# A change to a kernel

A Trainium2 kernel in raw Bass. Each change is traced through the code before it is run; then its result is given, and at the end why.

## The inputs

From the reference program:

~~~python
D_MODEL = 1024
BATCH = 1
SEQ = 512
DEPTH = 1
DEC_BATCH = 8
DEC_SEQ = 1
PAST_LEN = 4096
PAGE_SIZE = 128
A_WIDTH = D_MODEL
A_GROUPS = 8
A_GROUP_DIM = A_WIDTH // A_GROUPS
A_CHUNK = 128
B_DK = 128
B_DV = 128
B_HEADS = D_MODEL // B_DV
B_QK = B_HEADS * B_DK
B_V = B_HEADS * B_DV
C_QKV = 2 * B_QK + B_V
B_CONV = 4
B_CHUNK = 64
N_MEM = 256
M_HEADS = 4
M_HEAD_DIM = D_MODEL // M_HEADS
M_Q = M_HEADS * M_HEAD_DIM
N_GROUPS = 4
EXP_PER_GROUP = 8
N_EXPERTS = N_GROUPS * EXP_PER_GROUP
TOP_K = 2
D_EXPERT = 512
EPS = 1e-6
PROJ_SIZES = (A_WIDTH, A_WIDTH, C_QKV, B_V, B_HEADS, B_HEADS, M_Q, 3 * D_MODEL)
PROJ_WIDTH = 2 * A_WIDTH + C_QKV + B_V + 2 * B_HEADS + M_Q + 3 * D_MODEL
kernel_name = 'hybrid_gmlp_gdn_memxattn_hiermoe_step'
F32 = jnp.float32
~~~

The reference program's inputs, by name, type and shape:

~~~text
x_prompt: float32 [1, 512, 1024]
x_sample: float32 [8, 1, 1024]
mem_prompt: float32 [1, 256, 1024]
cache_mem_k: float32 [1, 8, 256, 4, 256]
cache_mem_v: float32 [1, 8, 256, 4, 256]
state_gdn: float32 [1, 8, 8, 128, 128]
state_conv: float32 [1, 8, 3, 3072]
norm_mix: float32 [1, 1024]
w_in: float32 [1, 1024, 10256]
b_gate: float32 [1, 3072]
w_s: float32 [1, 8, 128, 128]
b_s: float32 [1, 8, 128]
norm_a_v: float32 [1, 1024]
w_conv: float32 [1, 4, 3072]
a_log: float32 [1, 8]
dt_bias: float32 [1, 8]
norm_gdn_out: float32 [1, 128]
norm_mem: float32 [1, 1024]
w_mem_kv: float32 [1, 1024, 2048]
w_o: float32 [1, 1024, 1024]
norm_ffn: float32 [1, 1024]
w_router_group: float32 [1, 1024, 4]
b_router_group: float32 [1, 4]
w_router_expert: float32 [1, 1024, 32]
b_router_expert: float32 [1, 32]
w_exp_gate: float32 [1, 4, 8, 1024, 512]
w_exp_up: float32 [1, 4, 8, 1024, 512]
w_exp_down: float32 [1, 4, 8, 512, 1024]
norm_final: float32 [1024]
~~~

## The kernel

This version passes the check below. Parts that the changes do not touch are left out, as marked.

~~~python
from contextlib import ExitStack
import numpy as np
import concourse.bass as bass
from concourse import mybir
F32 = mybir.dt.float32
F32R = mybir.dt.float32r
BF16 = mybir.dt.bfloat16
I32 = mybir.dt.int32
ALU = mybir.AluOpType
ACT = mybir.ActivationFunctionType
AX = mybir.AxisListType
D = 1024
SEQ = 512
NS = 8
T = SEQ + NS
HALF = T // 2
KD = D // 128
NM = 256
NH = 8
MH = 4
CH = 128
NCH = SEQ // CH
BLK = 256
NG, EPG = 4, 8
NE = NG * EPG
DE = 512
CAP = 64
TT, NT = 104, 5
EPS = 1e-6
NPAIR = NE // 2
SC = 2 * KD
BLOCKS = [("av", 4), ("au", 4), ("mk", 4), ("mv", 4), ("ga", 4), ("qm", 4), ("gb", 4), ("z", 4),
          ("gc", 4), ("qkv", 12), ("wo", 4)]
BLOCK_KIND = [name for name, n in BLOCKS for _ in range(n)]
FIRST_BLOCK = {name: BLOCK_KIND.index(name) for name, _ in BLOCKS}
NBLK = len(BLOCK_KIND)
WO_BLOCK = FIRST_BLOCK["wo"]
WO_TILE = 2 * WO_BLOCK
# ... lines 39 to 79 left out
def make_schedule():
    after = {}
# ... lines 82 to 106 left out
    out = [("x_sumsq",)]
    for j in range(WO_TILE):
        out.append(("tile", j))
# ... lines 110 to 120 stand in the diff
for _e in SCHEDULE:
    _k = {"s_score": ("s_score",), "s_value": ("s_value",), "l2_sum": ("l2_sum",)}.get(_e[0], _e)
    if _e[0] in ("x_sumsq", "m_sumsq", "a_sumsq", "a_turn", "a_mix", "ba", "cumsum", "s_score", "s_cols",
                 "s_value", "s_back", "l2_sum", "l2_spread", "l2_s", "p_score", "p_turn", "p_value", "sd_bcast", "sd_state", "sd_ktok",
                 "sd_utok", "sd_outer") and _k not in SIDE:
        SIDE[_k] = len(SIDE)
NO_SIDE_MM = (("s_score",), ("s_value",), ("l2_sum",))
SIDE_MM = {_e: 1 + sum(SIDE[_f] < SIDE[_e] and _f not in NO_SIDE_MM for _f in SIDE) for _e in SIDE}
# ... lines 129 to 133 left out
def build_step(nc, a, o):
    ctx = ExitStack()
    with ctx:
        def sem(name):
            return ctx.enter_context(nc.semaphore(name))
# ... lines 139 to 141 left out
        at = 0
# ... lines 143 to 148 left out
        def place(name, shape, region, off=0, dt=F32):
            return nc.alloc_sbuf_tensor_at(name, shape, dt, offset=base + 4 * (words[region] + off))
# ... lines 151 to 159 left out
        rstd = fixed("rstd", [128, T])
# ... lines 161 to 181 left out
        def param(name, i=None, n=1):
            x, y = PARAM[name]
            return params[:, x:y] if i is None else params[:, x + i:x + i + n]
        x_in = place("x_in", [128, KD, T], "RA")
        x_sq = place("x_sq", [128, KD, T], "RA", 8 * T)
# ... lines 187 to 201 left out
        mem_h = place("mem_h", [128, KD, NM], "M", 0, F32R)
        mem_l = place("mem_l", [128, KD, NM], "M", 2048, F32R)
# ... lines 204 to 208 left out
        h2 = place("h2", [128, KD, T], "ZG")
        ht_h = place("ht_h", [128, KD, T], "HT", 0, F32R)
        ht_l = place("ht_l", [128, KD, T], "HT", 8 * T, F32R)
        dl = [[place(f"dl{h}_{n}", [128, 4, 128], "HT", (11 * h + n) * 512) for n in range(11)]
              for h in range(2)]
        h2p = [place(f"h2p{i}", [TT, NT, D], "HT", i * NT * D // 2, BF16) for i in range(3)]
        h2r = [place(f"h2r{i}", [TT, D], "HT", 3 * NT * D // 2 + i * D) for i in range(2)]
        y_hi = place("y_hi", [128, D], "HT", 3 * NT * D // 2 + 2 * D, F32R)
        y_lo = place("y_lo", [128, D], "HT", 3 * NT * D // 2 + 3 * D, F32R)
        mem = place("mem", [128, KD, NM], "CQ")
# ... lines 219 to 227 left out
        mk = place("mk", [128, KD, NM], "MKV")
# ... lines 229 to 237 left out
        w_r_h = place("w_r_h", [128, KD, NG + NE], "MKV", 288, F32R)
        w_r_l = place("w_r_l", [128, KD, NG + NE], "MKV", 576, F32R)
        raw = [place(f"raw{i}", [128, KD, BLK], "RAW", 2048 * i) for i in range(2)]
        w_h = [place(f"w_h{i}", [128, KD, BLK], "SPL", 4096 * i, F32R) for i in range(2)]
        w_l = [place(f"w_l{i}", [128, KD, BLK], "SPL", 4096 * i + 2048, F32R) for i in range(2)]
        k_tok = place("k_tok", [NS, NH, 128], "RAW")
# ... lines 244 to 249 stand in the diff
        e_down = [place("e_down0", [128, DE // 128, D], "RA", 8192), place("e_down1", [128, DE // 128, D], "RAW", 8192)]
        moe_at = [0]
# ... lines 252 to 268 left out
        rank = moe_buf("rank", [TT, NT, NE + 2])
# ... lines 270 to 286 left out
        fill = moe_z("fill", [1, 8])
        pp = [ctx.enter_context(nc.psum_tensor(f"pp{i}", [128, 2, 512], F32)) for i in range(4)]
        side = pp[3]
# ... lines 290 to 296 stand in the diff
        psum_free = [sem(f"psum_free{i}") for i in range(3)]
        tile_act = sem("tile_act")
        sq_ready, rstd_ready = sem("sq_ready"), sem("rstd_ready")
        h_norm, h_hi, h_lo = sem("h_norm"), sem("h_hi"), sem("h_lo")
        side_mm, side_free = sem("side_mm"), sem("side_free")
# ... lines 302 to 329 left out
        x1_ready = sem("x1_ready")
        router_mm, ht_mm, ht_hi, ht_lo = sem("router_mm"), sem("ht_mm"), sem("ht_hi"), sem("ht_lo")
# ... lines 332 to 334 left out
        ed_loaded = [sem(f"ed_loaded{i}") for i in range(2)]
        sc_free = sem("sc_free")
        sel_ready, pair_w_ready, gather_mm, xt_ready = (sem(n) for n in ("sel_ready", "pair_w_ready",
                                                                         "gather_mm", "xt_ready"))
        slot_w_ready, y_hi_ready = sem("slot_w_ready"), sem("y_hi_ready")
# ... lines 340 to 346 stand in the diff
        act_chain = sem("act_chain")
        QKV_DONE = 2 * NBLK
# ... lines 349 to 357 left out
        def out_of_psum(eng, j):
            eng.wait_ge(psum_free[j % 3], j // 3 + 1)
        @block.sync
        def _(sp):
# ... lines 362 to 366 left out
            def load_kv(n):
                if n >= 4:
                    sp.wait_ge(kv_used, n - 3)
                src = a["cache_k"][n] if n < NS else a["cache_v"][n - NS]
                sp.dma_start(kv_ring[:, n % 4, :], src).then_inc(kv_loaded[n % 4], 16)
            def pair(w, e, n):
                return a[w][bass.ds(e, n)].rearrange("o p (k n) -> p o k n", o=n, n=DE if w != "w_down" else D)
            def load_pair(e, used=None):
# ... lines 375 to 392 stand in the diff
            sp.dma_start(ws_t[:], a["ws_t"].rearrange("p (k n) -> p k n", k=NH)).then_inc(ws_loaded, 16)
            sp.dma_start(bs_row[:], a["bs"].rearrange("p (k n) -> p k n", k=NH)).then_inc(ws_loaded, 16)
            for ev in SCHEDULE:
                if ev[0] == "tile":
# ... lines 397 to 404 left out
                    if j == 31:
                        for i in range(29, 32):
                            out_of_psum(sp, i)
                        sp.dma_start(o["mk"].rearrange("p (k n) -> p k n", k=KD), mk[:]).then_inc(out_mem, 16)
# ... lines 409 to 417 left out
                    if j == QKV_TILE - 1:
                        sp.wait_ge(side_free, SIDE[("p_value", MH - 1)] + 1)
# ... lines 420 to 459 left out
            rounds = sp.value_load(n_rounds[0:1, 0:1], min_val=1, max_val=9)
# ... lines 461 to 474 left out
        def _(pe):
            mm = nc.tensor.matmul
            def begin(ev):
                n = SIDE[ev]
                if n:
                    pe.wait_ge(side_free, n)
# ... lines 481 to 488 left out
            def tile(j):
# ... lines 490 to 495 left out
                if j >= WO_TILE + 3:
                    pe.wait_ge(x1_ready, j - WO_TILE - 2)
# ... lines 498 to 504 stand in the diff
                    for k in range(KD):
                        for m_, w_ in ((mem_h, w_h), (mem_h, w_l), (mem_l, w_h)):
                            last = mm(ps[:, 0, 0:BLK], m_[:, k, ms], w_[s][:, k, :],
                                      start=(n == 0), stop=(n == 3 * KD - 1))
                            n += 1
                    last.then_inc(tile_mm, 1)
                    return
                cs = slice(i * 128, (i + 1) * 128)
                if what == "mk":
                    moving = [(ps[:, 0, 0:NM], slice(0, NM))]
                    xh, xl = mem_h, mem_l
                else:
# ... lines 517 to 522 stand in the diff
                                      start=(k == 0 and q == 0), stop=(k == KD - 1 and q == 2))
                last.then_inc(tile_mm, 1)
            def delta(c):
# ... lines 526 to 534 left out
                def four(hh, out, lhs, rhs):
                    for u in range(4):
                        last = mm(out[:, u, :], lhs(4 * hh + u, u), rhs(4 * hh + u, u), start=True, stop=True)
                    return last
# ... lines 539 to 576 left out
                if c == 0:
                    pe.wait_ge(side_free, len(SIDE))
                    for i in range(3):
                        pe.wait_ge(psum_free[i], WO_TILE // 3)
# ... lines 581 to 588 left out
                for l in range(6):
                    def m_t(hh):
# ... lines 591 to 594 left out
                        return four(hh, bank[hh][2], lambda h, u: dl[hh][1][:, u, :],
                                    lambda h, u: dl[hh][2][:, u, :])
                    def t_x(hh):
# ... lines 598 to 605 stand in the diff
                    each(f"tx{l}", t_x)
                def wk(hh):
                    wd(hh, "tu5")
                    wa(hh, "vb")
                    return four(hh, bank[hh][3], lambda h, u: dl[hh][5][:, u, :],
                                lambda h, u: dl[hh][3][:, u, :])
# ... lines 612 to 662 left out
            def experts(n, j):
# ... lines 664 to 687 left out
                for t in range(NT):
                    one = sel[j][:, t, :, :].rearrange("p a n -> p (a n)")
                    dst = pp[2][:, 0, t * TT:(t + 1) * TT] if t < 4 else pp[2][:, 1, 0:TT]
# ... lines 691 to 710 left out
            for ev in SCHEDULE:
# ... lines 712 to 801 left out
                elif e == "p_score":
                    begin(ev)
                    h = ev[1]
                    for c in range(NCH):
                        dst = side[:, c // 2, (c % 2) * NM:(c % 2 + 1) * NM]
# ... lines 807 to 864 left out
                elif e in ("sd_ktok", "sd_utok"):
                    begin(ev)
                    if e == "sd_utok":
                        pe.wait_ge(sd_u, 1)
                    for h in range(NH):
                        src = s_u[:, h, :] if e == "sd_utok" else qkv[:, NH + h, SEQ:T]
                        last = nc.tensor.transpose(side[0:NS, h // 4, (h % 4) * 128:(h % 4 + 1) * 128], src,
# ... lines 872 to 883 stand in the diff
                    delta(ev[1])
                elif e == "o_sum":
                    for hh in range(2):
                        pe.wait_ge(delta_dve[hh], dve_at(hh, NCH - 1, "s"))
                    for h in range(NH):
                        pe.wait_ge(on_sq, h + 1)
                        for hf in range(2):
                            last = mm(pp[0][0:16, hf, 0:HALF], const("pick")[:, 15 - h:31 - h],
# ... lines 892 to 902 left out
                elif e == "f_sumsq":
                    pe.wait_ge(x1_ready, 8)
                    sum_rows(pp[3], h2, sq_ready, 16, T).then_inc(fin_mm, 1)
                elif e == "router":
                    pe.wait_ge(wr_split, 1)
                    pe.wait_ge(h_lo, 32)
                    for t in range(NT):
# ... lines 910 to 922 stand in the diff
                            last = nc.tensor.transpose(
                                pp[1 + t % 3][0:TT, k // 4, (k % 4) * 128:(k % 4 + 1) * 128],
                                h2[:, k, t * TT:(t + 1) * TT], const("ident"))
                        last.then_inc(ht_mm, 1)
                elif e == "rank":
# ... lines 928 to 937 left out
                elif e == "moe":
                    pe.wait_ge(ht_lo, NT)
                    pe.wait_ge(rounds_set, 1)
                    rounds = pe.value_load(n_rounds[0:1, 0:1], min_val=1, max_val=9)
# ... lines 942 to 946 left out
                    pe.wait_ge(y_out, rounds * NPAIR + 1)
# ... lines 948 to 951 left out
        def _(act):
# ... lines 953 to 958 left out
            def split_hi(b):
                act.wait_ge(raw_loaded[b % 2], 16 * (b // 2 + 1))
                if b >= 2:
                    act.wait_ge(tile_mm, 2 * (b - 1))
                fn(w_h[b % 2][:], raw[b % 2][:], ACT.Copy).then_inc(hi_ready, 1)
            def squares(dst, src, done):
                for k in range(KD):
# ... lines 966 to 971 stand in the diff
                what, t = kind(j)
                b = j // 2
                if j % 2 == 0 and b + 1 < (WO_BLOCK if b < WO_BLOCK else NBLK) and b + 1 != WO_BLOCK + 1:
# ... lines 975 to 978 left out
                if what in ("av", "au"):
                    act.wait_ge(tile_mm, j + 1)
                    dst = av if what == "av" else au
                    fn(whole(dst[:, t, :]), ps, ACT.Gelu_apprx_tanh).then_inc(psum_free[j % 3], 1)
                elif what in ("ga", "gc"):
                    act.wait_ge(tile_mm, j + 1)
                    fn(ps, ps, ACT.Sigmoid, bias=param("b_gate", t + (16 if what == "gc" else 0)))\
                        .then_inc(tile_act, 1)
                elif what == "gb":
                    act.wait_ge(tile_mm, j + 1)
                    fn(whole(zg[:, t, :]), ps, ACT.Sigmoid, bias=param("b_gate", t + 8))\
                        .then_inc(psum_free[j % 3], 1)
                elif what == "z":
                    act.wait_ge(tile_mm, j + 1)
                    fn(ps, ps, ACT.Silu).then_inc(tile_act, 1)
                elif what == "qkv":
                    act.wait_ge(tile_mm, j + 1)
# ... lines 996 to 1001 left out
                    fn(whole(xpad[t % 2][:, 3:3 + T]), ps, ACT.Copy).then_inc(conv_copy, 1)
                    if t >= 2:
                        act.wait_ge(conv_silu, t - 1)
                    fn(whole(cacc[t % 2][:, :]), ps, ACT.Copy, scale=param("w_conv", 4 * t + 3))\
                        .then_inc(psum_free[j % 3], 1)
# ... lines 1007 to 1020 stand in the diff
                    for k in range(KD):
                        act.wait_ge(h_norm, k + 1)
                        fn(ht_h[:, k, :], x_in[:, k, :], ACT.Copy).then_inc(h_hi, 1)
                elif e == "m_sumsq":
                    act.wait_ge(mem_loaded, 16)
                    squares(mem_sq, mem, sq_ready)
                    act.wait_ge(side_mm, SIDE_MM[ev])
                    root_mean(side, D, NM).then_inc(side_free, 1)
                    for k in range(KD):
                        act.wait_ge(h_norm, 8 + k + 1)
                        fn(mem_h[:, k, :], mem[:, k, :], ACT.Copy).then_inc(h_hi, 1)
                elif e == "a_sumsq":
                    act.wait_ge(side_mm, SIDE_MM[ev])
                    root_mean(side, D, T).then_inc(side_free, 1)
                elif e == "a_turn":
                    act.wait_ge(side_mm, SIDE_MM[ev])
                    fn(av_tok[:, ev[1], :].rearrange("p (a n) -> p a n", a=2), side[:], ACT.Copy)\
                        .then_inc(side_free, 1)
                elif e == "ba":
                    act.wait_ge(wba_loaded, 16)
                    fn(w_ba_h[:], w_ba[:], ACT.Copy).then_inc(wba_hi, 1)
# ... lines 1042 to 1095 left out
                elif e == "delta":
# ... lines 1097 to 1117 left out
                    for hh in range(2):
                        wp(hh, "turn_u")
                        fn(dl[hh][2][:], bank[hh][2], ACT.Copy).then_inc(delta_act[hh], 1)
                    for hh in range(2):
                        wp(hh, "wk")
                        fn(dl[hh][9][:], bank[hh][3], ACT.Copy, scale=-1.0).then_inc(delta_act[hh], 1)
                    for hh in range(2):
                        wp(hh, "uu")
                        fn(dl[hh][10][:], bank[hh][0], ACT.Copy).then_inc(delta_act[hh], 1)
                elif e == "o_sum":
                    for hh in range(2):
                        act.wait_ge(delta_dve[hh], dve_at(hh, NCH - 1, "s"))
                        act.wait_ge(delta_pe[hh], pe_at(hh, NCH - 1, "ss"))
                    act.wait_ge(sd_o, 1)
                    for h in range(NH):
                        if h >= 4:
                            act.wait_ge(on_mm, h - 3)
                        fn(osq[h % 4][:], qkv[:, h, :], ACT.Square).then_inc(on_sq, 1)
                    act.wait_ge(on_mm, NH)
# ... lines 1137 to 1146 stand in the diff
                    act.wait_ge(wr_loaded, 16)
                    fn(w_r_h[:], w_r[:], ACT.Copy).then_inc(wr_hi, 1)
                elif e == "f_sumsq":
                    for k in range(KD):
                        act.wait_ge(x1_ready, k + 1)
                        fn(h2[:, k, :], x1[:, k, :], ACT.Square).then_inc(sq_ready, 1)
                    act.wait_ge(fin_mm, 1)
# ... lines 1154 to 1172 stand in the diff
                    def tokens(n):
                        act.wait_ge(gather_mm, n + 1)
                        fn(xt[:].rearrange("p (a k) n -> p a (k n)", a=2), pp[0][:], ACT.Copy).then_inc(xt_ready, 1)
                    tokens(0)
                    with act.Fori(0, rounds) as r:
                        with act.Fori(0, NPAIR // 2) as p:
                            for j in range(2):
                                n = (r * (NPAIR // 2) + p) * 2 + j
# ... lines 1181 to 1184 left out
                                fn(sel_t[j][:, 4 * TT:T], pp[2][:, 1, 0:TT], ACT.Copy).then_inc(selt_out, 1)
                                tokens(n + 1)
                                act.wait_ge(at_mm, n + 1)
                                fn(act_t[:].rearrange("p a n -> p (a n)"), pp[1][:, 0, :], ACT.Copy)\
                                    .then_inc(at_out, 1)
                                act.wait_ge(slot_w_ready, n + 1)
                                for hf in range(2):
                                    act.wait_ge(y_mm, n * 2 + hf + 1)
                                    fn(y_hi[:, hf * 512:(hf + 1) * 512], pp[2][:, hf, :], ACT.Copy,
# ... lines 1194 to 1200 stand in the diff
        @block.gpsimd
        def _(pool):
            tt = nc.gpsimd.tensor_tensor
            pool.wait_ge(const_in, 32)
            for ev in SCHEDULE:
# ... lines 1206 to 1232 left out
                elif e == "x_sumsq":
                    pool.wait_ge(ws_loaded, 32)
                    tt(ws_t[:], ws_t[:], const("triu").rearrange("p (o n) -> p o n", o=1)
                       .to_broadcast([128, NH, CH]), ALU.mult).then_inc(ws_masked, 1)
                elif e == "ba":
                    pool.wait_ge(wba_hi, 1)
                    tt(w_ba_l[:], w_ba[:], w_ba_h[:].bitcast(F32), ALU.subtract).then_inc(wba_split, 1)
                elif e == "sd_outer":
                    h = ev[1]
                    if h == 0:
                        pool.wait_ge(side_free, SIDE[("sd_state",)] + 1)
                    tt(s0[:, h, :, :], s0[:, h, :, :], s_bc[:, 1, :, h:h + 1].to_broadcast([128, NS, 128]),
                       ALU.mult).then_inc(sd_dec, 1)
                elif e == "m_split":
                    pool.wait_ge(wr_hi, 1)
                    tt(w_r_l[:], w_r[:], w_r_h[:].bitcast(F32), ALU.subtract).then_inc(wr_split, 1)
        @block.vector
        def _(dve):
            tt = nc.vector.tensor_tensor
            ts_ = nc.vector.tensor_scalar
            stt = nc.vector.scalar_tensor_tensor
# ... lines 1254 to 1259 left out
            def weights_lo(b):
                dve.wait_ge(hi_ready, b + 1)
                tt(w_l[b % 2][:], raw[b % 2][:], w_h[b % 2][:].bitcast(F32), ALU.subtract).then_inc(lo_ready, 1)
            def normed(dst, src, gain, n, done):
# ... lines 1264 to 1269 stand in the diff
                    tt(lo[:, k, :], src[:, k, :], hi[:, k, :].bitcast(F32), ALU.subtract).then_inc(h_lo, 1)
            def tile(j):
                what, t = kind(j)
                b = j // 2
                if j % 2 == 0 and b + 1 < (WO_BLOCK if b < WO_BLOCK else NBLK) and b + 1 != WO_BLOCK + 1:
                    weights_lo(b + 1)
                ps = pp[j % 3][:, :, 0:HALF]
                free = psum_free[j % 3]
                def whole(x):
                    return x.rearrange("p (a n) -> p a n", a=2)
                if what in ("mk", "mv", "qm", "wo"):
                    dve.wait_ge(tile_mm, j + 1)
                if what == "mk":
                    copy(mk[:, t, :], pp[j % 3][:, 0, 0:NM]).then_inc(free, 1)
# ... lines 1284 to 1295 left out
                elif what == "gc":
                    dve.wait_ge(tile_act, 16 + t + 1)
                    dve.wait_ge(side_free, SIDE[("p_value", t // 2)] + 1)
                    tt(whole(qc[:, t, :]), ps, whole(qc[:, t, :]), ALU.mult).then_inc(free, 1)
                elif what == "qkv":
                    out_of_psum(dve, j)
                    c_, x_ = cacc[t % 2], xpad[t % 2]
# ... lines 1303 to 1309 left out
                elif what == "wo":
                    dve.wait_ge(xres_loaded, 16)
                    tt(whole(x1[:, t, :]), ps, whole(x_res[:, t, :]), ALU.add).then_inc(x1_ready, 1)
            dve.wait_ge(const_in, 32)
            for ev in SCHEDULE:
                e = ev[0]
# ... lines 1316 to 1329 stand in the diff
                elif e == "a_mix":
                    g = ev[1]
                    if g == 0:
# ... lines 1333 to 1335 left out
                        link(tt(s_tmp[:], av[:, :, SEQ:T],
                                param("ws00").rearrange("p (g o) -> p g o", o=1).to_broadcast([128, NH, NS]), ALU.mult))
# ... lines 1338 to 1341 left out
                    tt(au[:, g:g + 2, 0:SEQ], side[:], au[:, g:g + 2, 0:SEQ], ALU.mult).then_inc(side_free, 1)
                elif e == "ba":
                    dve.wait_ge(side_mm, SIDE_MM[ev])
                    copy(ba[:, 0:4, :].rearrange("p c n -> p (c n)"), side[:, 0, 0:64])
                    copy(ba[0:NS, 4, :], side[0:NS, 0, 64:80]).then_inc(side_free, 1)
                    dve.wait_ge(side_free, SIDE[ev] + 1)
# ... lines 1348 to 1428 left out
                elif e == "sd_bcast":
# ... lines 1430 to 1438 left out
                    copy(s_qk[:].rearrange("p h b -> p (h b)"), side[:, 1, 0:NS * NH]).then_inc(side_free, 1)
                elif e == "sd_state":
                    dve.wait_ge(side_free, SIDE[("sd_bcast",)] + 1)
# ... lines 1442 to 1450 left out
                    tt(qkv[:, 0:NH, SEQ:T], s_qk[:], s_tmp[:], ALU.add).then_inc(side_free, 1)
                elif e == "sd_utok":
                    dve.wait_ge(side_mm, SIDE_MM[ev])
                    copy(u_tok[:].rearrange("p h n -> p (h n)").rearrange("p (a n) -> p a n", a=2), side[0:NS])\
                        .then_inc(side_free, 1)
                elif e == "sd_outer":
                    h = ev[1]
                    def diag(h):
                        if h >= 2:
                            dve.wait_ge(side_mm, SIDE_MM[("sd_outer", h - 2)])
                        tt(u_diag[h % 2][:], u_tok[:, h:h + 1, :].to_broadcast([NS, NS, 128]),
                           const("ident", NS)[:, 0:NS].rearrange("p (c o) -> p c o", o=1)
                           .to_broadcast([NS, NS, 128]), ALU.mult).then_inc(sd_diag, 1)
                    if h == 0:
                        dve.wait_ge(side_free, SIDE[("sd_utok",)] + 1)
                        diag(0)
                    if h + 1 < NH:
# ... lines 1468 to 1474 stand in the diff
                    if h == 0:
                        nc.vector.memset(small[:, 0, 1:2], 0.0).then_inc(sd_o, 1)
                elif e == "delta":
# ... lines 1478 to 1494 left out
                    for hh in range(2):
# ... lines 1496 to 1498 left out
                        tt(dl[hh][1][:], bank[hh][1], dl[hh][1][:], ALU.mult).then_inc(delta_dve[hh], 1)
                    for hh in range(2):
                        wp(hh, "kk")
                        dve.wait_ge(delta_dve[hh], dve_at(hh, c, "bs"))
                        tt(dl[hh][1][:], bank[hh][2], dl[hh][1][:], ALU.mult).then_inc(delta_dve[hh], 1)
# ... lines 1504 to 1508 left out
                    for hh in range(2):
                        link(tt(dl[hh][0][:], dl[hh][0][:], wide(const("triu")), ALU.mult))
                        wp(hh, "kq")
                        tt(dl[hh][0][:], bank[hh][3], dl[hh][0][:], ALU.mult).then_inc(delta_dve[hh], 1)
                    for hh in range(2):
                        wa(hh, "eg")
                        tt(dl[hh][8][:], qkv[:, 4 * hh:4 * hh + 4, cs], dl[hh][8][:], ALU.mult)\
                            .then_inc(delta_dve[hh], 1)
                    for l in range(6):
                        x, y = CONST["merge"]
                        mask = consts[:, x + l * 128:x + (l + 1) * 128]
                        for hh in range(2):
                            wp(hh, f"mt{l}")
# ... lines 1522 to 1528 stand in the diff
                        copy(qkv[:, 4 * hh:4 * hh + 4, cs], bank[hh][1]).then_inc(delta_dve[hh], 1)
                    for hh in range(2):
                        wp(hh, "ss")
# ... lines 1532 to 1540 left out
                elif e == "o_sum":
                    for hh in range(2):
                        dve.wait_ge(delta_dve[hh], dve_at(hh, NCH - 1, "s"))
                    for h in range(NH):
                        tt(zg[:, h, :], qkv[:, h, :], zg[:, h, :], ALU.mult).then_inc(on_z, 1)
                elif e == "o_spread":
# ... lines 1547 to 1554 left out
                    z = zg[:, h, :].rearrange("p (a n) -> p a n", a=2)
                    tt(z, pp[1 + h % 3][:, :, 0:HALF], z, ALU.mult).then_inc(on_mul, 1)
                    if h:
# ... lines 1558 to 1571 stand in the diff
                            param("b_router")[0:TT].rearrange("p (o n) -> p o n", o=1)
                            .to_broadcast([TT, NT, NG + NE]), ALU.add))
                    gl = lg[:, :, 0:NG]
# ... lines 1575 to 1594 left out
                    tt(r8[:, :, 4:8, 1], gl, wide(g_top, 4), ALU.subtract).then_inc(lg_ready, 1)
# ... lines 1596 to 1607 left out
                    def over_groups(x):
                        return x[:].rearrange("p t (o x) -> p t o x", o=1).to_broadcast([TT, NT, NG, EPG])
                    link(tt(comb[:].rearrange("p t (g x) -> p t g x", g=NG), over_groups(w8), o4, ALU.mult))
# ... lines 1611 to 1622 stand in the diff
                             hit[:], ALU.add, ALU.mult))
                    link(ts_(rank[:, :, 0:NE], rank[:, :, 0:NE], -1.0, None, ALU.add))
                    link(ts_(rank[:, :, NE:NE + 2], rank[:, :, 0:2], -float(CAP), None, ALU.add))
                    link(nc.vector.tensor_reduce(cnt[:, 0:1], pp[0][:, 1, 160:160 + NE], AX.X, ALU.max))
                    link(ts_(cnt[:, 8:16], const("rounds"), cnt[:, 0:1], None, ALU.is_lt))
# ... lines 1628 to 1635 left out
                    nc.vector.memset(fill[:, 0:1], 0.0).then_inc(sc_free, 2)
                elif e == "moe":
                    dve.wait_ge(rounds_set, 1)
                    dve.wait_ge(ht_mm, NT)
                    rounds = dve.value_load(n_rounds[0:1, 0:1], min_val=1, max_val=9)
# ... lines 1641 to 1648 left out
                    def add_back(n, s0_, s1_):
                        for s in range(s0_, s1_):
                            dc, hf = s // 2, s % 2
                            dve.wait_ge(sc_mm, n * SC + s + 1)
                            xs = x1[:, dc, hf * HALF:(hf + 1) * HALF]
                            tt(xs, pp[3][:, s % 2, 0:HALF], xs, ALU.add).then_inc(sc_free, 1)
                    one_hot(0, 0, 0)
                    with dve.Fori(0, rounds) as r:
                        with dve.Fori(0, NPAIR // 2) as p:
                            for j in range(2):
# ... lines 1659 to 1675 left out
                                for hf in range(2):
                                    dve.wait_ge(y_hi_ready, n * 2 + hf + 1)
                                    cs = slice(hf * 512, (hf + 1) * 512)
                                    last = stt(y_lo[:, cs], pp[2][:, hf, :], slot_w[:, 0:1], y_hi[:, cs].bitcast(F32),
                                               ALU.mult, ALU.subtract)
                                last.then_inc(y_out, 1)
                        dve.wait_ge(sel_ready, (r + 1) * NPAIR + 1)
                        ts_(rank[:], rank[:], -float(CAP), None, ALU.add).then_inc(rank_moved, 1)
# ... lines 1684 to 1691 stand in the diff
    import numpy as _np
    import concourse.bacc as _bacc
    from concourse.bass_utils import run_bass_kernel_spmd as _run
# ... lines 1695 to 1755 left out
~~~

## The check

Each version is built for the chip and then run in the instruction-level simulator with its race detector on. The run must end, and the outputs must be finite and agree with the reference within bounds. A version can fail by a data race, a semaphore race, a deadlock, NaN or inf, wrong values, a read of memory that it has not written, or a refusal by the build. The simulator fills memory that was never written with NaN and refuses most reads of bytes that still belong to an earlier tile. The race detector takes semaphore waits and drains, with what follows from them, as order. Queue order serves between TensorE's matmuls and transposes, except in the row-tile case below; on another engine it does not order a compute instruction's write after an earlier compute instruction's read, whatever the distance. It also counts as data races, when nothing orders them, two engines on one PSUM bank and 32-partition quadrant, reads included; two matmuls from different row tiles of one tiling mode into one bank and quadrant; and two Pool instructions in which different Q7 cores both read or both write the same 16 partitions, the cores being counted from each operand's start partition. A wait on an engine's compute instruction covers its earlier compute instructions. Most reads of SBUF or PSUM bytes last written under another tensor's name are refused, padding included.

## Change 1, to the kernel above

~~~diff
--- before.py
+++ after.py
@@ -110,11 +110,11 @@
         out += after.get(j, [])
     out += [("conv_s",), ("l2_spread", 6), ("l2_spread", 7), ("l2_s",)]
     out += [("sd_bcast",), ("sd_state",), ("sd_ktok",), ("sd_utok",)] + [("sd_outer", h) for h in range(NH)]
-    out += [("delta", c) for c in range(NCH)]
+    out += [("delta", 0), ("wo_split",)] + [("delta", c) for c in range(1, NCH)]
     out += [("o_sum",)] + [("o_spread", h) for h in range(NH)]
     out += [("m_split",)]
     out += [("tile", j) for j in range(WO_TILE, 2 * NBLK)]
-    out += [("f_sumsq",), ("router",), ("h_turn",), ("rank",), ("moe",), ("final",)]
+    out += [("f_sumsq",), ("h_turn", 0, 3), ("router",), ("h_turn", 3, NT), ("rank",), ("moe",), ("final",)]
     return out
 SCHEDULE = make_schedule()
 SIDE = {}
@@ -244,6 +244,8 @@
         u_tok = place("u_tok", [NS, NH, 128], "RAW", 1024)
         u_diag = [place(f"u_diag{i}", [NS, NS, 128], "RAW", 2048 + 1024 * i) for i in range(2)]
         s0 = place("s0", [128, NH, NS, 128], "SPL")
+        hr_h = place("hr_h", [128, KD, T], "RAW", 0, F32R)
+        hr_l = place("hr_l", [128, KD, T], "RAW", KD * T, F32R)
         fsq = place("fsq", [128, KD, T], "RA")
         e_gate = place("e_gate", [128, 2, KD, DE], "RA")
         e_up = place("e_up", [128, 2, KD, DE], "RAW")
@@ -290,7 +292,8 @@
         bank = [[pp[2 * h + i // 2][:, i % 2, :].rearrange("p (u n) -> p u n", u=4) for i in range(4)]
                 for h in range(2)]
         const_in = sem("const_in")
-        x_loaded, mem_loaded, ws_loaded = sem("x_loaded"), sem("mem_loaded"), sem("ws_loaded")
+        x_loaded = [sem(f"x_loaded{i}") for i in range(2)]
+        mem_loaded, ws_loaded = sem("mem_loaded"), sem("ws_loaded")
         raw_loaded = [sem(f"raw_loaded{i}") for i in range(2)]
         hi_ready, lo_ready = sem("w_hi_ready"), sem("w_lo_ready")
         tile_mm = sem("tile_mm")
@@ -340,7 +343,7 @@
         gate_mm, gu_mm, silu_done, act_ready = (sem(n) for n in ("gate_mm", "up_mm", "silu_done", "act_ready"))
         at_mm, at_out, y_mm, y_out = (sem(n) for n in ("act_turned_mm", "act_turned_out", "y_mm", "y_out"))
         selt_mm, selt_out, sc_mm = (sem(n) for n in ("sel_turned_mm", "sel_turned_out", "sc_mm"))
-        ht_part = sem("ht_part")
+        ht_part, ht_mid = sem("ht_part"), sem("ht_mid")
         fin_mm, fin_sq, fin_done, rank_moved = (sem(n) for n in (
             "fin_mm", "fin_sq", "fin_done", "rank_moved"))
         dve_chain = sem("dve_chain")
@@ -375,18 +378,21 @@
                 if used is not None:
                     sp.wait_ge(gate_mm, used)
                 sp.dma_start(e_gate[:], pair("w_gate", e, 2)).then_inc(eg_loaded, 16)
-                if used is not None:
+                if used is None:
+                    sp.dma_start(e_down[0][:], pair("w_down", e, 1)[:, 0]).then_inc(ed_loaded[0], 16)
+                    sp.wait_ge(router_mm, 1)
+                else:
                     sp.wait_ge(gu_mm, used)
-                else:
-                    sp.wait_ge(tile_mm, 2 * NBLK)
                 sp.dma_start(e_up[:], pair("w_up", e, 2)).then_inc(eu_loaded, 16)
                 if used is not None:
                     sp.wait_ge(y_mm, 2 * used)
-                for i in range(2):
-                    sp.dma_start(e_down[i][:], pair("w_down", e + i, 1)[:, 0]).then_inc(ed_loaded[i], 16)
+                    sp.dma_start(e_down[0][:], pair("w_down", e, 1)[:, 0]).then_inc(ed_loaded[0], 16)
+                sp.dma_start(e_down[1][:], pair("w_down", e + 1, 1)[:, 0]).then_inc(ed_loaded[1], 16)
+            xk = a["x_t"].rearrange("p (k n) -> p k n", k=KD)
+            for i in range(2):
+                sp.dma_start(x_in[:, 4 * i:4 * i + 4, :], xk[:, 4 * i:4 * i + 4, :]).then_inc(x_loaded[i], 16)
             sp.dma_start(consts[:], a["consts"]).then_inc(const_in, 16)
             sp.dma_start(params[:], a["params"]).then_inc(const_in, 16)
-            sp.dma_start(x_in[:], a["x_t"].rearrange("p (k n) -> p k n", k=KD)).then_inc(x_loaded, 16)
             sp.dma_start(mem[:], a["mem_t"].rearrange("p (k n) -> p k n", k=KD)).then_inc(mem_loaded, 16)
             load_block(0)
             load_block(1)
@@ -498,7 +504,9 @@
                 elif j >= 3 and j < WO_TILE:
                     pe.wait_ge(psum_free[j % 3], j // 3)
                 need = {"mk": 16, "mv": 16, "wo": 24}.get(what, 8)
-                pe.wait_ge(h_lo, need)
+                first = j in (0, 2 * FIRST_BLOCK["mk"], WO_TILE)
+                if not first:
+                    pe.wait_ge(h_lo, need)
                 if what == "mv":
                     ms = slice(i * 128, (i + 1) * 128)
                     n = 0
@@ -517,6 +525,8 @@
                     moving = [(ps[:, hf, 0:HALF], slice(hf * HALF, (hf + 1) * HALF)) for hf in range(2)]
                     xh, xl = ht_h, ht_l
                 for k in range(KD):
+                    if first:
+                        pe.wait_ge(h_lo, need - KD + k + 1)
                     for q, (w_, x_) in enumerate(((w_h, xh), (w_h, xl), (w_l, xh))):
                         for dst, ts in moving:
                             last = mm(dst, w_[s][:, k, cs], x_[:, k, ts],
@@ -598,8 +608,9 @@
                         wd(hh, f"x{l}")
                         if l == 0:
                             wd(hh, "at")
-                        four(hh, bank[hh][3], lambda h, u: dl[hh][3][:, u, :],
-                             lambda h, u: dl[hh][4][:, u, :])
+                        if l < 5:
+                            four(hh, bank[hh][3], lambda h, u: dl[hh][3][:, u, :],
+                                 lambda h, u: dl[hh][4][:, u, :])
                         return four(hh, bank[hh][2], lambda h, u: dl[hh][4][:, u, :],
                                     lambda h, u: dl[hh][3][:, u, :])
                     each(f"mt{l}", m_t)
@@ -872,12 +883,17 @@
                                                    const("ident"))
                     last.then_inc(side_mm, 1)
                 elif e == "sd_outer":
-                    begin(ev)
                     h = ev[1]
+                    if h == 0:
+                        begin(ev)
+                    elif h == 1:
+                        pe.wait_ge(psum_free[2], WO_TILE // 3)
+                    else:
+                        pe.wait_ge(side_free, SIDE[ev] - 1)
                     pe.wait_ge(sd_diag, h + 1)
                     pe.wait_ge(side_free, SIDE[("sd_ktok",)] + 1)
                     for i in range(2):
-                        last = mm(side[:, i, :], k_tok[:, h, :], u_diag[h % 2][:, 4 * i:4 * i + 4, :],
+                        last = mm(pp[3 - h % 2][:, i, :], k_tok[:, h, :], u_diag[h % 2][:, 4 * i:4 * i + 4, :],
                                   start=True, stop=True)
                     last.then_inc(side_mm, 1)
                 elif e == "delta":
@@ -910,13 +926,14 @@
                         n = 0
                         ts = slice(t * TT, (t + 1) * TT)
                         for k in range(KD):
-                            for x_, w_ in ((ht_h, w_r_h), (ht_h, w_r_l), (ht_l, w_r_h)):
+                            for x_, w_ in ((hr_h, w_r_h), (hr_h, w_r_l), (hr_l, w_r_h)):
                                 last = mm(pp[0][0:TT, 0, t * 36:(t + 1) * 36], x_[:, k, ts], w_[:, k, :],
                                           start=(n == 0), stop=(n == 3 * KD - 1))
                                 n += 1
                     last.then_inc(router_mm, 1)
                 elif e == "h_turn":
-                    for t in range(NT):
+                    pe.wait_ge(h_norm, 24)
+                    for t in range(ev[1], ev[2]):
                         if t >= 3:
                             pe.wait_ge(ht_lo, t - 2)
                         for k in range(KD):
@@ -966,6 +983,7 @@
                     fn(dst[:, k, :], src[:, k, :], ACT.Square).then_inc(done, 1)
             def root_mean(ps, n, w):
                 dst = rstd[:, 0:w].rearrange("p (a n) -> p a n", a=2)
+                nc.scalar.preload_act_table_set("natural_log_exp_and_others")
                 link(fn(dst, ps[:, :, 0:w // 2], ACT.Ln, bias=const("eps"), scale=1.0 / n))
                 return fn(rstd[:, 0:w], rstd[:, 0:w], ACT.Exp, scale=-0.5)
             def tile(j):
@@ -1007,14 +1025,16 @@
                     if t >= 1:
                         act.wait_ge(conv_sum, t)
                         fn(qkv[:, t - 1, 0:SEQ], cacc[(t - 1) % 2][:, 0:SEQ], ACT.Silu).then_inc(conv_silu, 1)
-            act.wait_ge(const_in, 32)
             for ev in SCHEDULE:
                 e = ev[0]
                 if e == "tile":
                     tile(ev[1])
                 elif e == "x_sumsq":
-                    act.wait_ge(x_loaded, 16)
-                    squares(x_sq, x_in, sq_ready)
+                    for k in range(KD):
+                        if k % 4 == 0:
+                            act.wait_ge(x_loaded[k // 4], 16)
+                        fn(x_sq[:, k, :], x_in[:, k, :], ACT.Square).then_inc(sq_ready, 1)
+                    act.wait_ge(const_in, 32)
                     split_hi(0)
                     act.wait_ge(side_mm, SIDE_MM[ev])
                     root_mean(side, D, T).then_inc(side_free, 1)
@@ -1137,10 +1157,11 @@
                     link(fn(orn[:].rearrange("p (a n) -> p a n", a=2), pp[0][0:16, :, 0:HALF], ACT.Ln,
                             bias=const("eps", 16), scale=1.0 / 128))
                     fn(orn[:], orn[:], ACT.Exp, scale=-0.5).then_inc(on_rows, 1)
-                elif e == "m_split":
+                elif e == "wo_split":
                     act.wait_ge(out_s0, 16)
                     split_hi(WO_BLOCK)
                     split_hi(WO_BLOCK + 1)
+                elif e == "m_split":
                     for k in range(KD):
                         act.wait_ge(on_done, k + 1)
                         fn(ht_h[:, k, :], mrg[:, k, :], ACT.Copy).then_inc(h_hi, 1)
@@ -1154,19 +1175,22 @@
                     root_mean(pp[3], D, T).then_inc(rstd_ready, 1)
                     for k in range(KD):
                         act.wait_ge(h_norm, 16 + k + 1)
-                        fn(ht_h[:, k, :], h2[:, k, :], ACT.Copy).then_inc(h_hi, 1)
+                        fn(hr_h[:, k, :], h2[:, k, :], ACT.Copy).then_inc(h_hi, 1)
                 elif e == "router":
                     act.wait_ge(lg_ready, 1)
                     link(fn(r8[:, :, 4:8, 0], r8[:, :, 4:8, 1], ACT.Exp))
                     fn(r8[:, :, 0:1, 3], r8[:, :, 0:1, 2], ACT.Exp).then_inc(lg_exp, 1)
                 elif e == "h_turn":
-                    act.wait_ge(router_mm, 1)
-                    for t in range(NT):
+                    def middle(t):
+                        act.wait_ge(ht_part, t + 1)
+                        fn(h2p[1][:, t, :], h2r[t % 2][:], ACT.Copy).then_inc(ht_mid, 1)
+                    for t in range(ev[1], ev[2]):
                         act.wait_ge(ht_mm, t + 1)
                         fn(h2p[0][:, t, :].rearrange("p (a n) -> p a n", a=2), pp[1 + t % 3][0:TT], ACT.Copy)\
                             .then_inc(ht_hi, 1)
-                        act.wait_ge(ht_part, t + 1)
-                        fn(h2p[1][:, t, :], h2r[t % 2][:], ACT.Copy).then_inc(ht_hi, 1)
+                        if t > ev[1]:
+                            middle(t - 1)
+                    middle(ev[2] - 1)
                 elif e == "moe":
                     act.wait_ge(rounds_set, 1)
                     rounds = act.value_load(n_rounds[0:1, 0:1], min_val=1, max_val=9)
@@ -1194,7 +1218,7 @@
                                        scale=slot_w[:, 0:1]).then_inc(y_hi_ready, 1)
                 elif e == "final":
                     for k in range(KD):
-                        act.wait_ge(x1_ready, 8 + k + 1)
+                        act.wait_ge(sc_free, rounds * (NPAIR * SC) + 2 + 2 * (k + 1))
                         fn(fsq[:, k, :], x1[:, k, :], ACT.Square).then_inc(fin_sq, 1)
                     act.wait_ge(fin_mm, 2)
                     root_mean(pp[0], D, T).then_inc(rstd_ready, 1)
@@ -1264,6 +1288,15 @@
                 for k in range(KD):
                     stt(dst[:, k, :], src[:, k, :], param(gain, k), rstd[:, 0:n], ALU.mult, ALU.mult)\
                         .then_inc(done, 1)
+            def normed_split(dst, src, gain, n, done, lo, hi, at):
+                for k in range(KD + 1):
+                    if k < KD:
+                        stt(dst[:, k, :], src[:, k, :], param(gain, k), rstd[:, 0:n], ALU.mult, ALU.mult)\
+                            .then_inc(done, 1)
+                    if k:
+                        dve.wait_ge(h_hi, at + k)
+                        tt(lo[:, k - 1, :], dst[:, k - 1, :], hi[:, k - 1, :].bitcast(F32), ALU.subtract)\
+                            .then_inc(h_lo, 1)
             def split_lo(lo, hi, src, at):
                 for k in range(KD):
                     dve.wait_ge(h_hi, at + k + 1)
@@ -1316,14 +1349,12 @@
                 if e == "tile":
                     tile(ev[1])
                 elif e == "x_sumsq":
+                    weights_lo(0)
                     dve.wait_ge(side_free, SIDE[ev] + 1)
-                    weights_lo(0)
-                    normed(x_in, x_in, "norm_mix", T, h_norm)
-                    split_lo(ht_l, ht_h, x_in, 0)
+                    normed_split(x_in, x_in, "norm_mix", T, h_norm, ht_l, ht_h, 0)
                 elif e == "m_sumsq":
                     dve.wait_ge(side_free, SIDE[ev] + 1)
-                    normed(mem, mem, "norm_mem", NM, h_norm)
-                    split_lo(mem_l, mem_h, mem, 8)
+                    normed_split(mem, mem, "norm_mem", NM, h_norm, mem_l, mem_h, 8)
                 elif e == "a_sumsq":
                     dve.wait_ge(side_free, SIDE[ev] + 1)
                     normed(av, av, "norm_a_v", T, a_normed)
@@ -1468,7 +1499,7 @@
                         diag(h + 1)
                     dve.wait_ge(side_mm, SIDE_MM[ev])
                     dve.wait_ge(sd_dec, h + 1)
-                    tt(s0[:, h, :, :].rearrange("p (a b) n -> p a (b n)", a=2), side[:],
+                    tt(s0[:, h, :, :].rearrange("p (a b) n -> p a (b n)", a=2), pp[3 - h % 2][:],
                        s0[:, h, :, :].rearrange("p (a b) n -> p a (b n)", a=2), ALU.add).then_inc(side_free, 1)
                     dve.wait_ge(side_free, SIDE[ev] + 1)
                     nc.vector.memset(small[:, 0, 0:1], 0.0).then_inc(sd_new, 1)
@@ -1522,7 +1553,8 @@
                             tt(dl[hh][4][:], bank[hh][2], wide(mask), ALU.mult).then_inc(delta_dve[hh], 1)
                         for hh in range(2):
                             wp(hh, f"tx{l}")
-                            tt(dl[hh][2][:], dl[hh][2][:], bank[hh][3], ALU.subtract)
+                            if l < 5:
+                                tt(dl[hh][2][:], dl[hh][2][:], bank[hh][3], ALU.subtract)
                             tt(dl[hh][3][:], dl[hh][3][:], bank[hh][2], ALU.subtract).then_inc(delta_dve[hh], 1)
                     for hh in range(2):
                         wp(hh, "oo")
@@ -1558,14 +1590,15 @@
                         merge(h - 1)
                     if h == NH - 1:
                         merge(h)
-                elif e == "m_split":
+                elif e == "wo_split":
                     weights_lo(WO_BLOCK)
                     weights_lo(WO_BLOCK + 1)
+                elif e == "m_split":
                     split_lo(ht_l, ht_h, mrg, 16)
                 elif e == "f_sumsq":
                     dve.wait_ge(rstd_ready, 1)
                     normed(h2, x1, "norm_ffn", T, h_norm)
-                    split_lo(ht_l, ht_h, h2, 24)
+                    split_lo(hr_l, hr_h, h2, 24)
                 elif e == "router":
                     dve.wait_ge(router_mm, 1)
                     link(tt(lg[:], pp[0][0:TT, 0, 0:180].rearrange("p (t n) -> p t n", t=NT),
@@ -1611,12 +1644,18 @@
                     tt(hit[:].rearrange("p t (g x) -> p t g x", g=NG), over_groups(ing), o4, ALU.mult)\
                         .then_inc(hit_ready, 1)
                 elif e == "h_turn":
-                    for t in range(NT):
-                        dve.wait_ge(ht_hi, 2 * t + 1)
+                    def low(t):
+                        dve.wait_ge(ht_mid, t + 1)
+                        tt(h2p[2][:, t, :], h2r[t % 2][:], h2p[1][:, t, :], ALU.subtract).then_inc(ht_lo, 1)
+                    for t in range(ev[1], ev[2]):
+                        dve.wait_ge(ht_hi, t + 1)
+                        if t >= 2:
+                            dve.wait_ge(ht_lo, t - 1)
                         tt(h2r[t % 2][:].rearrange("p (a n) -> p a n", a=2), pp[1 + t % 3][0:TT],
                            h2p[0][:, t, :].rearrange("p (a n) -> p a n", a=2), ALU.subtract).then_inc(ht_part, 1)
-                        dve.wait_ge(ht_hi, 2 * t + 2)
-                        tt(h2p[2][:, t, :], h2r[t % 2][:], h2p[1][:, t, :], ALU.subtract).then_inc(ht_lo, 1)
+                        if t > ev[1]:
+                            low(t - 1)
+                    low(ev[2] - 1)
                 elif e == "rank":
                     dve.wait_ge(rank_mm, 1)
                     link(stt(rank[:, :, 0:NE], pp[0][0:TT, 1, 0:NT * NE].rearrange("p (t n) -> p t n", t=NT), 1.0,
@@ -1684,8 +1723,6 @@
                         dve.wait_ge(rank_moved, r + 1)
                     add_back(rounds * NPAIR, 0, SC)
                 elif e == "final":
-                    dve.wait_ge(sc_free, rounds * (NPAIR * SC) + 2 + SC)
-                    nc.vector.memset(fill[:, 0:1], 0.0).then_inc(x1_ready, 8)
                     dve.wait_ge(rstd_ready, 2)
                     normed(x1, x1, "norm_final", T, fin_done)
 def kernel(**inputs):
~~~

### Trace

1. Hunks in order.
- Schedule: `wo_split` follows `("delta", 0)`; `h_turn` is split into t 0..2 before `router` and t 3..4 after it.
- `hr_h`, `hr_l`: new F32R tiles in RAW, words 0..4159 and 4160..8319.
- Semaphores: `x_loaded[0..1]`, `ht_mid`.
- `load_pair`: the first call loads `e_down[0]` early and waits `router_mm` 1 in place of `tile_mm`; x loads in two halves, first.
- PE `tile`: per-k `h_lo` waits for j = 0, 16, 80.
- PE `t_x`: the `bank[hh][3]` product is dropped at l = 5.
- PE `sd_outer`: output alternates `pp[3]`, `pp[2]`.
- PE router reads `hr_*`; `h_turn` waits `h_norm` 24.
- ACT: table preload; `const_in` wait moved; `wo_split`; `hr_h` writes; `h_turn` with `ht_mid`; `final` waits `sc_free`.
- DVE: `normed_split`; `sd_outer` reads `pp[3 - h % 2]`; l < 5; `wo_split`; `hr_l`; `h_turn`; the `final` memset is removed.

2. Start. ACT squares chunk k after `x_loaded[k // 4]` reaches 16, and each semaphore has one DMA. Does the in-place DVE normalisation overtake the squares? It waits `side_free` 1, from `root_mean`, a later ACT instruction, which covers them. `weights_lo(0)` keeps `hi_ready` 1, and `split_hi(0)` follows `raw_loaded`. Whether the helper `fn` reads `consts` for a Square is in lines left out.

3. `normed_split`. Trip 0 writes `dst[0]` (`h_norm` 1). Trip 1 writes `dst[1]`, waits `h_hi` at+1 and subtracts chunk 0. Trip 8 waits at+8 only. ACT copy k waits `h_norm` k+1, which is issued before DVE's wait on `h_hi` k+1, so no cycle forms. The DVE read of `dst[k-1]` follows its write through `h_norm` and `h_hi`.

4. Per-k waits. FIRST_BLOCK: av 0, mk 8, wo 40, so WO_TILE = 80 and NBLK = 44. j = 0 waits 1..8, j = 16 waits 9..16, j = 80 waits 17..24. `h_lo` counts x 1–8, mem 9–16, mrg 17–24, h2 25–32, in agreement with the router's `h_lo` 32. Tile 16 is `mk`, not `mv`, so it does reach the k loop.

5. `sd_outer` banks. h = 0 writes `pp[3]` after `begin`. h = 1 writes `pp[2]` after `psum_free[2]` 80 // 3 = 26. Tiles j < 80 with j % 3 = 2 are 2, 5, ..., 77: 26 tiles, so the last reader is covered. h ≥ 2 waits `SIDE[ev] - 1`, the value given by DVE's add for h−2, the last reader of that bank. PE writes h+1 while DVE reads h: different tensors, different banks. `delta(0)` waits `side_free` `len(SIDE)`, the add of h = 7 out of `pp[2]`. Is the `side_free` wait ambiguous? The `sd_outer` increments all come from DVE, each followed by `dve.wait_ge(side_free, SIDE[ev] + 1)`. `u_diag[h % 2]` keeps its `side_mm` wait on h−2.

6. l = 5. PE and DVE drop the same product, and `each` still receives the `bank[hh][2]` matmul for its increment. After the loop `wk` reads `dl[5]`, `dl[3]`, and ACT overwrites `dl[hh][2]` with `turn_u`. That overwrite needs the last DVE write of `dl[2]` (l = 4) and PE reads at `mt5` to be complete; `delta_dve` for l = 4 follows that write and PE's later increments follow from it. A reader of the l = 5 value of `dl[2]` is not printed.

7. `wo_split`. `split_hi(40)` waits `raw_loaded[0]` 16·21, `tile_mm` 78 and `out_s0` 16; `split_hi(41)` waits `tile_mm` 80. `out_s0` frees SPL from `s0`. Could these waits close a cycle with delta 1? They need SP loads, the store behind `out_s0` and tiles before 80. SP's order for blocks 40, 41 is in lines left out. In DVE, `weights_lo` reads `raw`, which overlays `k_tok`/`u_diag` and is rewritten under its own name by the load.

8. `hr_h`, `hr_l` in RAW. `raw[0..1]` occupy words 0..4095. ACT writes `hr_h[k]` after `h_norm` 17+k, which follows `rstd_ready`, `fin_mm` and `x1_ready` 8, so all wo tiles and their `weights_lo` reads are done. `hr_l` ends at 8320, 128 words into `e_down1` (8192). `e_up` (0..8191) and `e_down[1]` are both issued after `sp.wait_ge(router_mm, 1)`, the last read of `hr_*`. Both tiles are written in full under their own names before the router's `h_lo` 32.

9. Early `e_down[0]`. It writes RA words 8192..12287, now right after `e_gate` (0..8191) and without `tile_mm` 88. What lives in RA from 8192 then? The printed tenant is `x_sq`, words 4160..8319, dead since `x_sumsq`. The other RA tenants and the wait before the first `load_pair` are in lines left out, so the printed lines show no conflict and no closing wait.

10. `h_turn` moved before the router. PE waits `h_norm` 24, the last `h2` write. t = 0, 1, 2 write `pp[1]`, `pp[2]`, `pp[3]`. `pp[3]` was read by `root_mean`, before `rstd_ready` 1 and so before `h_norm` 24; `pp[1]`, `pp[2]` were read by wo adds under `x1_ready` 8. t = 3 waits `ht_lo` 1, t = 4 `ht_lo` 2, behind both readers of the bank. The router writes `pp[0]` alone. `h2p` and the start of `h2r[0]` overlay `ht_h`/`ht_l`, last read by wo tile 87, which precedes `x1_ready` 8; that is why dropping `router_mm` from ACT is covered.

11. ACT/DVE interleave. ACT: hi0, hi1, mid0, hi2, mid1, mid2. DVE: part0, part1, low0, part2, low1, low2. ACT and DVE share a bank only in order, through `ht_hi` t+1. part2 overwrites `h2r[0]` after `ht_lo` 1 (low0, itself after mid0). part3 waits `ht_lo` 2, part4 `ht_lo` 3. mid0 needs part0, which needs hi0; low0 needs mid0; hi2 needs only PE. No wait points forward. In the second half, ACT's router Exp needs `lg_ready`, which depends on `router_mm`, issued by PE before t = 3.

12. `final`. `sc_free` starts at 2; the removed wait shows the base `rounds·NPAIR·SC + 2` before the last `add_back`. Chunk k is added by s = 2k, 2k+1, giving base + 2(k+1), the new wait. ACT reads chunk k while DVE writes later chunks only. `rounds` is the ACT value loaded in `moe`, used after its loop as the DVE and PE sections do with theirs. `fsq` in RA overlays `e_gate` and part of `e_down0`; the first final `add_back` follows scatter matmuls that come after those expert matmuls on PE. The removed wait also ordered the in-place `normed(x1, ...)`; `rstd_ready` 2 follows all eight squares, and the eighth waits base + 16. No printed line still waits `x1_ready` above 8.

13. `preload_act_table_set`. A new builder call naming a set that the Trainium skill, ScalarE: Activation LUTs, lists as holding both exp and ln. On the call itself the Trainium skill does not say.

14. Weighing. No printed line gives a certain fault. The riskiest printed access is the `e_up`/`e_down[1]` load over `hr_h`/`hr_l`, closed by `sp.wait_ge(router_mm, 1)`. Open possibilities, all on unseen lines: a race from the early `e_down[0]`, the SP order around `wo_split`, a refusal of the preload call. The forecast is a pass.

Verdict before the run: it passes the check (chance of passing: 66 in 100).

### Result

The version passed the check.

## Why change 1 passed

A near version failed with a data race:

~~~text
RaceCondition: Single-core race (core 0)
WRITE(h2r0_122) without proper synchronization with prior op READ(h2r0_122) which is DVE instruction #652, but this WRITE is only synchronized with DVE instructions through #650.
Prior Instruction I-10797 : DVE TensorTensor wait:S[ht_mid]>=1 out=[dt.bfloat16@h2p2_121_set:[[5120, 104], [1, 1024]]] in=[dt.float32@h2r0_122_set:[[1024, 104], [1, 1024]], dt.bfloat16@h2p1_120_set:[[5120, 104], [1, 1024]]] op=AluOpType.subtract  update:S[ht_lo]++1
[cut]
~~~

From that version to this one:

~~~diff
--- before.py
+++ after.py
@@ -1650,4 +1650,6 @@
                     for t in range(ev[1], ev[2]):
                         dve.wait_ge(ht_hi, t + 1)
+                        if t >= 2:
+                            dve.wait_ge(ht_lo, t - 1)
                         tt(h2r[t % 2][:].rearrange("p (a n) -> p a n", a=2), pp[1 + t % 3][0:TT],
                            h2p[0][:, t, :].rearrange("p (a n) -> p a n", a=2), ALU.subtract).then_inc(ht_part, 1)
~~~

The weakest place is the two-slot ring `h2r[t % 2]` in DVE's `h_turn`. The change delays `low(t - 1)` until after the subtraction for t, so DVE runs part0, part1, low0, part2. `low(0)` reads `h2r[0]`, and part2, the next DVE instruction, writes `h2r[0]` again.

The check's rule decides it: outside TensorE, queue order does not order a compute instruction's write after an earlier compute instruction's read; a semaphore wait does. The message shows that pair: the prior READ of `h2r0_122` is I-10797, which waits `ht_mid` ≥ 1 and increments `ht_lo`, so it is low0, DVE #652. The WRITE was ordered only through #650; its own line is cut from the message, but part2 is the first printed write of `h2r[0]` after low0. That fits part0: `ht_hi` 3 follows ACT's `middle(0)`, which waits `ht_part` 1.

The line `dve.wait_ge(ht_lo, t - 1)` closes it: t = 2, 3, 4 wait 1, 2, 3, the `low` of t − 2 on the same slot. ACT's read of that slot is covered too, since `low` waits `ht_mid`.

In the original, part2 waited `ht_hi` 5, the ACT copy after `ht_mm` 3. ACT issued that copy after its wait on `ht_part` 2, which part1 gives. In the original DVE order part1 came after low0, and a wait on an engine's compute instruction covers its earlier compute instructions, so low0's read was covered there. The Trainium skill, VectorE: DVE Perf Modes, measures only the read-after-write case, so harm on the chip is not run.

The trace in hindsight. Step 4 miscounted the blocks: `qkv` has 12, so `wo` starts at block 48, WO_TILE = 96 and NBLK = 52, not 40, 80 and 44. The error runs on. In steps 1 and 4 the third per-k tile is j = 96. In step 5 the `psum_free[2]` wait is 96 // 3 = 32, for tiles 2, 5, ..., 95. In step 7 the calls are `split_hi(48)`, with `raw_loaded[0]` 16·25 and `tile_mm` 94, and `split_hi(49)`, with `tile_mm` 96. In step 9 the dropped wait is `tile_mm` 104, and in step 10 the last wo tile is 103. The orderings argued there hold with the right numbers. Step 12 was wrong that `fsq` overlays part of `e_down0`: `fsq` covers RA words 0..4159, inside `e_gate`, and `e_down0` starts at 8192. Step 11 decided it: it listed DVE's order part0, part1, low0, part2 and closed the `h2r[0]` overwrite with `ht_lo` 1, then 2 and 3, the line the near version lacked. Step 14 ranked the `e_up`/`e_down[1]` load over `hr_h`/`hr_l` as riskiest, while the failure on record lies in `h2r`. Steps 2, 6, 7 and 9 rested on left-out lines, step 13 on an unknown builder call. The pass settles these for the check: the early `e_down[0]` load raised no race, `wo_split` closed no cycle, the preload call built, and dropping the l = 5 product kept the values within bounds.

To carry over. When a DVE loop is software-pipelined over a two-slot buffer, check that a wait or an explicit drain, or what follows from one, puts each rewrite of a slot after that slot's last reader, also when the reader is the previous instruction on the same engine.
